# Re-timing of the output-phase weight preparation: branch and output weight pieces placed on the GateS/SiluS cadence, and unit preparation shifted by a constant

A Trainium2 kernel in Tile, reviewed for correctness before it was run.

## The reference

~~~python
import math
import jax
import jax.numpy as jnp
from jax import lax
import numpy as np
D_MODEL = 1024
BATCH = 1
SEQ = 2048
DEPTH = 1
HEAD_DIM = 64
A_Q_HEADS = 8
A_KV_HEADS = 2
A_WINDOW = 128
B_GROUPS = ((128, 1), (512, 4), (2048, 16))
B_HEADS_PER_GROUP = 8
A_WIDTH = A_Q_HEADS * HEAD_DIM
B_WIDTH = B_HEADS_PER_GROUP * HEAD_DIM
N_BRANCHES = 2
N_BUCKETS = 32
MAX_DISTANCE = 1024
REL_HEADS = A_Q_HEADS + len(B_GROUPS) * B_HEADS_PER_GROUP
PROJ_SIZES = (A_WIDTH, A_KV_HEADS * HEAD_DIM, A_KV_HEADS * HEAD_DIM,
              len(B_GROUPS) * B_WIDTH, len(B_GROUPS) * B_WIDTH, len(B_GROUPS) * B_WIDTH,
              A_WIDTH, B_WIDTH, N_BRANCHES * D_MODEL)
IN_WIDTH = sum(PROJ_SIZES)
EPS = 1e-6
NEG_INF = -1e30
kernel_name = "hybrid_gated_window_dilated_attention_block"
def rms_norm(x, gain):
    xf = x.astype(jnp.float32)
    y = xf * lax.rsqrt(jnp.mean(xf * xf, axis=-1, keepdims=True) + EPS)
    return (y * gain.astype(jnp.float32)).astype(x.dtype)
def t5_bucket(rel):
    half = N_BUCKETS // 2
    max_exact = half // 2
    ret = (rel > 0).astype(jnp.int32) * half
    n = jnp.abs(rel)
    nf = jnp.maximum(n, max_exact).astype(jnp.float32)
    large = max_exact + (jnp.log(nf / max_exact) / math.log(MAX_DISTANCE / max_exact)
                         * (half - max_exact)).astype(jnp.int32)
    large = jnp.minimum(large, half - 1)
    return ret + jnp.where(n < max_exact, n, large)
def banded_attention(q, k, v, half_window, stride, bias_table, sink):
    bsz, L, H, dh = q.shape
    KV = k.shape[2]
    G = H // KV
    blk = half_window
    nb = -(-L // blk)
    Lp = nb * blk
    pad = Lp - L
    qb = jnp.pad(q, ((0, 0), (0, pad), (0, 0), (0, 0))).reshape(bsz, nb, blk, KV, G, dh)
    def windows(t):
        tp = jnp.pad(t, ((0, 0), (blk, blk + pad), (0, 0), (0, 0))).reshape(bsz, nb + 2, blk, KV, dh)
        return jnp.concatenate([tp[:, :-2], tp[:, 1:-1], tp[:, 2:]], axis=2)
    kw = windows(k)
    vw = windows(v)
    scores = jnp.einsum('bnqkgd,bnmkd->bkgnqm', qb, kw).astype(jnp.float32)
    qi = jnp.arange(blk)
    mi = jnp.arange(3 * blk)
    rel = mi[None, :] - blk - qi[:, None]
    bias = bias_table[t5_bucket(rel * stride)]
    bias = bias.transpose(2, 0, 1).reshape(KV, G, 1, blk, 3 * blk).astype(jnp.float32)
    blocks = jnp.arange(nb)[:, None, None] * blk
    qpos = blocks + qi[None, :, None]
    kpos = blocks - blk + mi[None, None, :]
    valid = (kpos >= 0) & (kpos < L) & (jnp.abs(kpos - qpos) <= half_window)
    logits = jnp.where(valid, scores + bias, NEG_INF)
    lse = jax.nn.logsumexp(logits, axis=-1)
    if sink is not None:
        lse = jnp.logaddexp(lse, sink.astype(jnp.float32).reshape(KV, G, 1, 1))
    probs = jnp.exp(logits - lse[..., None])
    out = jnp.einsum('bkgnqm,bnmkd->bnqkgd', probs.astype(v.dtype), vw)
    out = out.reshape(bsz, Lp, H, dh)[:, :L]
    lse = lse.transpose(0, 3, 4, 1, 2).reshape(bsz, Lp, H)[:, :L]
    return out, lse
def dilated_group(q, k, v, window, dilation, bias_table):
    bsz, S, H, dh = q.shape
    L = S // dilation
    def to_sub(t):
        return t.reshape(bsz, L, dilation, H, dh).transpose(0, 2, 1, 3, 4).reshape(bsz * dilation, L, H, dh)
    out, lse = banded_attention(to_sub(q), to_sub(k), to_sub(v), window // (2 * dilation),
                                dilation, bias_table, None)
    out = out.reshape(bsz, dilation, L, H, dh).transpose(0, 2, 1, 3, 4).reshape(bsz, S, H, dh)
    lse = lse.reshape(bsz, dilation, L, H).transpose(0, 2, 1, 3).reshape(bsz, S, H)
    return out, lse
def head_rms_norm(t, gain):
    return rms_norm(t, gain)
def setup_inputs(seed: int = 0) -> dict:
    key = jax.random.key(seed)
    ks = jax.random.split(key, 16)
    f32 = jnp.float32
    x = jax.random.normal(ks[0], (BATCH, SEQ, D_MODEL), f32)
    norm_gain = 1.0 + 0.02 * jax.random.normal(ks[1], (DEPTH, D_MODEL), f32)
    w_in = jax.random.normal(ks[2], (DEPTH, D_MODEL, IN_WIDTH), f32) * D_MODEL ** -0.5
    q_norm_a = 1.0 + 0.02 * jax.random.normal(ks[3], (DEPTH, HEAD_DIM), f32)
    k_norm_a = 1.0 + 0.02 * jax.random.normal(ks[4], (DEPTH, HEAD_DIM), f32)
    q_norm_b = 1.0 + 0.02 * jax.random.normal(ks[5], (DEPTH, HEAD_DIM), f32)
    k_norm_b = 1.0 + 0.02 * jax.random.normal(ks[6], (DEPTH, HEAD_DIM), f32)
    sink_a = 0.5 * jax.random.normal(ks[7], (DEPTH, A_Q_HEADS), f32)
    rel_bias = 0.5 * jax.random.normal(ks[8], (N_BUCKETS, REL_HEADS), f32)
    w_branch_a = jax.random.normal(ks[9], (DEPTH, A_WIDTH, D_MODEL), f32) * A_WIDTH ** -0.5
    w_branch_b = jax.random.normal(ks[10], (DEPTH, B_WIDTH, D_MODEL), f32) * B_WIDTH ** -0.5
    b_merge = 0.1 * jax.random.normal(ks[11], (DEPTH, N_BRANCHES, D_MODEL), f32)
    w_out = jax.random.normal(ks[12], (DEPTH, D_MODEL, D_MODEL), f32) * D_MODEL ** -0.5
    return {"x": x, "norm_gain": norm_gain, "w_in": w_in, "q_norm_a": q_norm_a,
            "k_norm_a": k_norm_a, "q_norm_b": q_norm_b, "k_norm_b": k_norm_b,
            "sink_a": sink_a, "rel_bias": rel_bias, "w_branch_a": w_branch_a,
            "w_branch_b": w_branch_b, "b_merge": b_merge, "w_out": w_out}
def reference(x, norm_gain, w_in, q_norm_a, k_norm_a, q_norm_b, k_norm_b, sink_a,
              rel_bias, w_branch_a, w_branch_b, b_merge, w_out):
    bsz, S, D = x.shape
    n_groups = len(B_GROUPS)
    scale = HEAD_DIM ** -0.5
    split_idx = [int(i) for i in np.cumsum(PROJ_SIZES)[:-1]]
    for layer in range(DEPTH):
        h = rms_norm(x, norm_gain[layer])
        proj = h @ w_in[layer]
        qa, ka, va, qb, kb, vb, ga, gb, mg = jnp.split(proj, split_idx, axis=-1)
        qa = head_rms_norm(qa.reshape(bsz, S, A_Q_HEADS, HEAD_DIM), q_norm_a[layer]) * scale
        ka = head_rms_norm(ka.reshape(bsz, S, A_KV_HEADS, HEAD_DIM), k_norm_a[layer])
        va = va.reshape(bsz, S, A_KV_HEADS, HEAD_DIM)
        ya, _ = banded_attention(qa, ka, va, A_WINDOW, 1, rel_bias[:, :A_Q_HEADS], sink_a[layer])
        ya = ya.reshape(bsz, S, A_WIDTH) * jax.nn.silu(ga)
        qb = head_rms_norm(qb.reshape(bsz, S, n_groups, B_HEADS_PER_GROUP, HEAD_DIM), q_norm_b[layer]) * scale
        kb = head_rms_norm(kb.reshape(bsz, S, n_groups, B_HEADS_PER_GROUP, HEAD_DIM), k_norm_b[layer])
        vb = vb.reshape(bsz, S, n_groups, B_HEADS_PER_GROUP, HEAD_DIM)
        outs = []
        lses = []
        for g, (window, dilation) in enumerate(B_GROUPS):
            c0 = A_Q_HEADS + g * B_HEADS_PER_GROUP
            o, l = dilated_group(qb[:, :, g], kb[:, :, g], vb[:, :, g], window, dilation,
                                 rel_bias[:, c0:c0 + B_HEADS_PER_GROUP])
            outs.append(o)
            lses.append(l)
        alpha = jax.nn.softmax(jnp.stack(lses, axis=0), axis=0)
        yb = jnp.sum(alpha[..., None].astype(x.dtype) * jnp.stack(outs, axis=0), axis=0)
        yb = yb.reshape(bsz, S, B_WIDTH) * jax.nn.silu(gb)
        br_a = ya @ w_branch_a[layer]
        br_b = yb @ w_branch_b[layer]
        gates = jax.nn.sigmoid(mg.reshape(bsz, S, N_BRANCHES, D).astype(jnp.float32)
                               + b_merge[layer].astype(jnp.float32)).astype(x.dtype)
        merged = gates[:, :, 0] * br_a + gates[:, :, 1] * br_b
        x = x + merged @ w_out[layer]
    return x
_drawn_inputs = setup_inputs
def setup_inputs(seed=0):
    import zlib
    import numpy as np
    out = dict(_drawn_inputs(seed))
    spreads = {}
    factors = {'norm_gain': 8.0,
     'q_norm_a': 8.0,
     'k_norm_a': 8.0,
     'q_norm_b': 8.0,
     'k_norm_b': 8.0,
     'sink_a': 8.0,
     'rel_bias': 3.027,
     'b_merge': 8.0}
    for name, (base, spread) in spreads.items():
        noise = np.random.default_rng([zlib.crc32(name.encode()), seed]).standard_normal(out[name].shape)
        drawn = base * np.exp(spread * noise) if base else spread * noise
        out[name] = jnp.asarray(drawn.astype(out[name].dtype))
    for name, factor in factors.items():
        out[name] = (out[name] * factor).astype(out[name].dtype)
    return out
~~~

## The kernel before

This version passed the check below.

Parts that the change does not touch are left out, as marked.

~~~python
from contextlib import ExitStack
import heapq
import numpy as np
import concourse.bass as bass
import concourse.tile as tile
from concourse import mybir
from concourse.masks import make_identity
F32 = mybir.dt.float32
F16 = mybir.dt.float16
I32 = mybir.dt.int32
AF = mybir.ActivationFunctionType
OP = mybir.AluOpType
AX = mybir.AxisListType
PSUM = bass.MemoryType.PSUM
DRAM = bass.MemoryType.DRAM
S = 2048
D = 1024
NT = S // 128
NCH = D // 128
HD = 64
EPS = 1e-6
DIL = (1, 4, 16)
QKE = 2.0 ** -22
PSC = 2.0 ** 14
VSC = 2.0 ** -16
SX = 2.0 ** 8
SE = S + 256
NG = 12
def unit_order():
    us = [("A", 0, 0)]
    for p in range(4):
        us.append(("B", p, 1))
        if p == 0:
            us.append(("A", 1, 0))
        us.append(("B", p, 2))
        us.append(("B", p, 0))
    return us
UNITS = unit_order()
NU = len(UNITS)
NPAIR = 8 * NU
EVAC = (0.015, 0.025, 0.11)
NORM = (0.028, 0.14, 0.324, 0.63, 0.748, 0.908, 0.972, 1.155, 1.24)
LS = 2.899
LAGS = {'A': (-0.03, 0, 0.017, 0.142, 0.274, 0.354, 0.434), 'B': (-0.156, -0.001, 0.06, 0.2, 0.32, 0.456, 0.556)}
LV = {'A': 1.065, 'B': 1.829}
OUT = 0.007
A_MERGE = (0.085, 0.224, 0.51, 0.59, 1.398, 0.699)
B_MERGE = (-0.037, 0.133, 0.333, 0.507, 0.665, 0.991)
Y_PART = (-0.02, 0.571, 0.797, 0.981, 1.031)
GATE = (-0.062, 0.084, 0.255)
W_STEP = (0.1, 0.6, 1.9, 0.445, 4.186, 0.117, 0.301)
W_MAX = (3.542, 3.596)
G_PREP = (5.907,)
N_PREP = (5.948, 6.756, 7.277)
Y_MAX = (0.02, 0.445, 0.485)
S_AT = (0.2, 44.0)
P_AT, P_STEP, PS, Y_AT, WS, WF = 100.0, 13.0, .9, 11.3, 2.0, .3
Y_S = 4.0
M_AT = {0: (1.0, (5.0, 6.6, 8.2, 9.8, 11.4, 13.0, 14.6)), 1: (1.0, (6.5, 8.7, 10.9, 13.1, 15.3, 17.5, 19.7)),
        7: (.7, (3.5, 5.4, 7.3, 9.2, 11.1, 13.5, 26.4))}
X_SQ = (5.098, 1.401, 9.651, 2.051)
X_CH = (9.3, 2.65, 1.024, 0.955, 1.155, 1.305)
X_ST = (1.3, 0.179)
X_G = (7.5, 15.282, 45.87)
X_GP = (2.1, 5.694, 7.094, 7.694, 8.894, 10.194)
X_GS = 6.5
X_W = (14.0, 38.0, 48.0, 1.1, 4.8, 5.2, 6.3, 0.6, 50.255)
X_TH = (0.8, 2.173, 3.5)
XT_BUFS = 14
KQ_BUFS = 6
VT_BUFS = 10
PT_BUFS = 4
N_BIAS_A = 384
N_BIAS_B = 256
def block_kernel(tc, x, w_units, w_gate, w_mrg, w_out, w_bra, w_brk, gain, qkg, sink, bias_a, bias_b, b_merge, out):
    nc = tc.nc
    V = nc.vector
    A = nc.scalar
    G = nc.gpsimd
    T = nc.tensor
    es = ExitStack()
    cst = es.enter_context(tc.tile_pool(name="cst", bufs=1))
    xs = ExitStack()
    xp = xs.enter_context(tc.tile_pool(name="xp", bufs=1, side="right"))
    wps = ExitStack()
    wp = wps.enter_context(tc.tile_pool(name="wp", bufs=2, side="right"))
    sm = es.enter_context(tc.tile_pool(name="sm", bufs=4))
    us = es.enter_context(tc.tile_pool(name="us", bufs=1))
    ubuf = us.tile([128, 192], F32, name="ubuf")
    ucount = [0]
    def ucol():
        ucount[0] += 1
        return ubuf[:, ucount[0] - 1:ucount[0]]
    dr = es.enter_context(tc.tile_pool(name="dr", bufs=1, space=DRAM))
    done = set()
    idf = cst.tile([128, 128], F32, name="idf")
    make_identity(nc, idf[:])
    ones = cst.tile([128, 128], F32, name="ones")
    G.memset(ones[:], 1.0)
    XH = xp.tile([128, NCH, SE], F16, name="XH")
    XL = xp.tile([128, NCH, SE], F16, name="XL")
    gp2, gi2 = [], []
    def pow2(mx, name):
        m = sm.tile([128, 1], F32, name="pw_m")
        V.tensor_scalar(m[:], mx, 2.0 ** -14, None, OP.max)
        p = sm.tile([128, 1], F32, name="pw_p")
        V.tensor_scalar(p[:].bitcast(I32), m[:].bitcast(I32), 0x7F800000, None, OP.bitwise_and)
        r = sm.tile([128, 1], F32, name="pw_r")
        V.reciprocal(r[:], p[:])
        s = ucol()
        inv = ucol()
        V.tensor_scalar(s[:], r[:], 2.0 ** 14, None, OP.mult)
        V.tensor_scalar(inv[:], p[:], 2.0 ** -14, None, OP.mult)
        return s, inv
    wtiles = {}
    def raw_tile():
        return wp.tile([128, NCH, 384], F32, name="wraw", bufs=1)
    wfull = {}
    def split_tiles(u):
        wfull[u] = [wp.tile([128, 3584], F16, name=f"w{k}") for k in "hl"]
        return [t[:, :3072].rearrange("p (a b) -> p a b", b=384) for t in wfull[u]]
    def w_load(u, parts=(0, 1, 2, 3)):
        if u not in wtiles:
            wtiles[u] = [raw_tile()]
        raw = wtiles[u][0]
        src, n = (w_units[u], 384) if u < NU else (w_mrg[u - NU], 256)
        for i in parts:
            nc.sync.dma_start(out=raw[:, 2 * i:2 * i + 2, :n], in_=src[:, 2 * i:2 * i + 2, :])
    held = [False, True]
    def norm_sum(sq, n=4):
        if held[0]:
            return None
        held[0] = held[1]
        ps = norm_bank[0]()
        T.matmul(ps[:, 0:n], lhsT=ones[:], rhs=sq, start=True, stop=True)
        return ps[:, 0:n]
    def norm_pow(ps):
        held[0] = False
        m = sm.tile([128, 1], F32, name="wm1")
        V.tensor_reduce(m[:], ps, AX.X, OP.add)
        V.tensor_scalar(m[:], m[:], 2.0 ** -28, None, OP.max)
        p = sm.tile([128, 1], F32, name="pw_p")
        V.tensor_scalar(p[:].bitcast(I32), m[:].bitcast(I32), -0.5, float(0x5F3759DF), OP.mult, OP.add)
        V.tensor_scalar(p[:].bitcast(I32), p[:].bitcast(I32), 0x7F800000, None, OP.bitwise_and)
        s = ucol()
        inv = ucol()
        V.tensor_scalar(s[:], p[:], 2.0 ** 14, None, OP.mult)
        V.reciprocal(inv[:], s[:])
        return s, inv
    def w_square(u, i):
        raw = wtiles[u][0]
        if i == 0:
            wtiles[u] += split_tiles(u) + [sm.tile([128, 4], F32, name="wsq")]
        n = 384 if u < NU else 256
        c = slice(2 * i, 2 * i + 2)
        A.activation(wtiles[u][2][:, c, :n], raw[:, c, :n], AF.Square, accum_out=wtiles[u][3][:, i:i + 1])
    def w_sum(u):
        ps = norm_sum(wtiles[u][3][:])
        if ps is None:
            return False
        wtiles[u][3] = ps
    def w_pow(u):
        raw, wh, wl, ps = wtiles[u]
        s, inv = norm_pow(ps)
        wtiles[u] = [raw, s, inv, wh, wl]
    def w_hi(u, i):
        n = 384 if u < NU else 256
        raw, s, inv, wh, wl = wtiles[u]
        c = slice(2 * i, 2 * i + 2)
        A.activation(wh[:, c, :n], raw[:, c, :n], AF.Copy, scale=s[:])
    def w_lo(u, i):
        n = 384 if u < NU else 256
        raw, s, inv, wh, wl = wtiles[u]
        c = slice(2 * i, 2 * i + 2)
        V.scalar_tensor_tensor(wl[:, c, :n], raw[:, c, :n], s[:], wh[:, c, :n], OP.mult, OP.subtract)
        if i == 3:
            done.add(("w", u))
    def w_scale(u):
        for i in range(4):
            w_gain(u, i)
            w_square(u, i)
        for f in (w_sum, w_pow):
            f(u)
    def w_split(u):
        for i in range(4):
            w_hi(u, i)
            w_lo(u, i)
    def rs_guess(a, n):
        y = sm.tile([128, 10], F32, name="rs_y")
        A.activation(y[:, :n], a, AF.Ln)
        A.activation(y[:, :n], y[:, :n], AF.Exp, scale=-0.5)
        return y[:, :n]
    def rs_newton(a, yv, r, n, pool):
        t = sm.tile([128, 10], F32, name="rs_t")
        tv = t[:, :n]
        if pool:
            G.tensor_tensor(tv, yv, yv, OP.mult)
            G.tensor_tensor(tv, tv, a, OP.mult)
            G.tensor_scalar(tv, tv, -0.5, 1.5, OP.mult, OP.add)
            G.tensor_tensor(r, tv, yv, OP.mult)
        else:
            V.tensor_tensor(tv, yv, yv, OP.mult)
            V.scalar_tensor_tensor(tv, tv, -0.5, a, OP.mult, OP.mult)
            V.scalar_tensor_tensor(r, tv, 1.5, yv, OP.add, OP.mult)
    zd = [dr.tile([2, S, 132], F32, name=f"zd{p}") for p in range(4)]
    ytd = dr.tile([8, 128, S], F32, name="ytd")
    gtd = [dr.tile([128, S], F32, name=f"gtd{c}") for c in range(2)]
    mgd = dr.tile([2, 8, 128, S], F32, name="mgd")
    ymx = us.tile([128, 32], F32, name="ymx")
# ... lines 210 to 212 left out
    gp = gps.enter_context(tc.tile_pool(name="gp", bufs=1, side="right"))
    pj_p = main.enter_context(tc.tile_pool(name="pj", bufs=2, space=PSUM))
    s_p = main.enter_context(tc.tile_pool(name="sp", bufs=3, space=PSUM))
    pt_p = main.enter_context(tc.tile_pool(name="pt", bufs=1, space=PSUM))
    norm_bank = [lambda: pt_p.tile([128, 512], F32, name="pt")]
    pv_p = main.enter_context(tc.tile_pool(name="pv", bufs=2, space=PSUM))
# ... lines 219 to 234 left out
    def g_load(c, raw=None):
        if raw is None:
            raw = sp0.tile([128, NCH, 128], F32, name="graw", bufs=2)[:]
        nc.sync.dma_start(out=raw, in_=w_gate[c])
        gw[c] = [raw]
    def g_square(c):
        gh = sp0.tile([128, NCH, 128], F16, name="gh", bufs=2)
        gl = sp0.tile([128, NCH, 128], F16, name="gl", bufs=2)
        sq = sm.tile([128, 1], F32, name="gsq")
# ... lines 244 to 263 left out
    def g_step(c, q):
        assert ("g", c) in done
        gh, gl, ih = gw[c][:3]
        ps = pj_p.tile([128, 512], F32, name="pj")
        return tproj_list(ps, gh, gl, 0, q), gate_steps(ps, c, q, ih, None)
    def gate_steps(ps, c, q, ih, m):
        th = []
        def tanh():
            th.append(gp.tile([128, 512], F32, name="yo", bufs=3))
# ... lines 273 to 307 left out
    sp0 = st.enter_context(tc.tile_pool(name="sp0", bufs=1))
    qg = sp0.tile([128, 4, HD], F32, name="qg")
    snk = cst.tile([128, 8], F32, name="snk")
    nsnk = cst.tile([128, 8], F32, name="nsnk")
    bmt = cst.tile([128, 16], F32, name="bmt")
    GT, ISIG, NSIG = [], [], []
    bmh = cst.tile([128, 16], F32, name="bmh")
    xts, xss, xps = {}, {}, {}
    def x_load(t):
        xts[t] = sp0.tile([128, D], F32, name="xt", bufs=XT_BUFS)
# ... lines 318 to 327 left out
    def x_square(t):
        g = groups[t]
        if t == g[0]:
            xss[g] = [sm.tile([128, 4], F32, name="xss")]
        jk = sp0.tile([128, D], F16, name="jk")
# ... lines 333 to 337 left out
    def x_newton(g):
        ss, y = xss[g]
        xss[g] = sm.tile([128, 4], F32, name="xr")
# ... lines 341 to 344 left out
    gb = sp0.tile([128, D], F32, name="gb")
    def gain_load():
        nc.sync.dma_start(out=gb[:], in_=gain.broadcast_to([128, D]))
    def gain_scale():
        m = sm.tile([128, 1], F32, name="gm")
# ... lines 350 to 356 left out
    def x_turn(t, h):
        xps[t, h] = ps = s_p.tile([128, 4, 128], F32, name="s")
# ... lines 359 to 369 left out
    def head_gain(b):
        g = cst.tile([128, HD], F32, name=f"g{b}")
        V.scalar_tensor_tensor(g[:], qg[:, 2 * b, :], -(HD ** -0.5), qg[:, 2 * b + 1, :], OP.mult, OP.mult)
        m = sm.tile([128, 1], F32, name="gm")
# ... lines 374 to 430 left out
    for q in range(4):
        ready = ready_time(4 * q + 3) + .1
        pos = max(pos, ready)
        until(pos)
        assert all(("x", t, h) in done for t in range(4 * q, 4 * q + 4) for h in range(2))
# ... lines 436 to 443 left out
    wk = main.enter_context(tc.tile_pool(name="wk", bufs=2, reuse_waits="tile"))
    bp = main.enter_context(tc.tile_pool(name="bp", bufs=1, reuse_waits="tile"))
    def xclass(X, g, r):
        return X[:].rearrange("p c (j d) -> p c d j", d=DIL[g])[:, :, r, :]
    class Unit:
        def __init__(self, u):
# ... lines 450 to 463 left out
            if self.kind == "A" or self.g == 0:
                self.nm = us.tile([128, NT, self.nq], F32, name=f"nm{self.kind}", bufs=2)
        def scales(self):
            s, inv = wtiles[self.u][1:3]
            sig = sm.tile([128, 1], F32, name="sig")
# ... lines 469 to 475 left out
        def bias_load(self):
            big = self.u % 2 == 0
            b = bp.tile([128, 4, N_BIAS_A] if big else [128, 4, 128], F32, name=f"b{self.u % 2}")
# ... lines 479 to 489 left out
    class Pair:
# ... lines 491 to 494 left out
        def matmuls(self, i):
            un, (r, c) = self.un, self.subsets[i]
            self.ps[i] = ps = pj_p.tile([128, 512], F32, name="pj")
# ... lines 498 to 514 left out
        def evac_qk(self, i):
            if i == 0:
                self.rw = wk.tile([128, 640], F32, name="rw")
            n = self.nh * HD
            A.activation(self.rw[:, n * i:n * i + n], self.ps[i][:, :n], AF.Copy)
        def v_hi(self, i):
# ... lines 521 to 524 left out
            if un.shift and self.subsets[i][1] == 0:
                vt = wk.tile([128, 2, 130], F16, name="vw", bufs=4)
            else:
                vt = wk.tile([128, 2, 130], F16, name="vt", bufs=VT_BUFS)
# ... lines 529 to 536 left out
        def square(self):
            n = 2 * self.nh * HD
            self.sp = wk.tile([128, 2, 6, 2, HD], F16, name="spl")
            self.sq = self.sp[:].rearrange("p a b c d -> p (a b c d)").bitcast(F32)
            A.activation(self.sq[:, :n], self.rw[:, :n], AF.Square)
        def stats(self):
            n = 2 * self.nh
            ss = sm.tile([128, 10], F32, name="qss")
# ... lines 545 to 547 left out
        def newton(self):
            n = 2 * self.nh
            self.rr = sm.tile([128, 10], F32, name="qr")
# ... lines 551 to 572 left out
        def turn(self):
            for i, s in enumerate(self.subsets):
                if self.un.shift and s[1] == 0:
                    kq = wk.tile([128, 6, 128], F16, name="kq0", bufs=3)
                else:
                    kq = wk.tile([128, 6, 128], F16, name="kq", bufs=KQ_BUFS)
                nc.sync.dma_start_transpose(out=kq[:], in_=self.sp[:, i].rearrange("p a b c -> p (a b c)"))
                self.un.kq[s] = kq
    class Item:
# ... lines 582 to 610 left out
        def room(self):
            un, W, w = self.un, self.W, self.width
            pr = wk.tile([128, 768], F32, name="pr")
# ... lines 614 to 618 left out
        def logits(self):
            un = self.un
            q = un.kq[(self.r, self.i)]
            if un.kind == "A":
                self.sv = [s_p.tile([128, 512], F32, name="s")[:, :self.W] for _ in range(2)]
            else:
                t = s_p.tile([128, 512], F32, name="s")
# ... lines 626 to 641 left out
        def maxima(self):
            un, W = self.un, self.W
            if not (un.kind == "A" or un.g == 0):
                self.z = wk.tile([128, 2, 66], F32, name="z", bufs=6)
# ... lines 646 to 654 left out
        def hi(self):
            n = 2 * len(self.segs)
            self.sp = wk.tile([128, 1536], F16, name="p2", bufs=3)[:, :256 * n]
# ... lines 658 to 661 left out
        def turn(self):
            n = 2 * len(self.segs)
            pt = wk.tile([128, 1536], F16, name="pt16", bufs=PT_BUFS)[:, :256 * n]
# ... lines 665 to 667 left out
        def values(self):
            un, n = self.un, len(self.segs)
            self.po = pv_p.tile([128, 2, 72], F32, name="pv")
# ... lines 671 to 676 left out
        def z_load(self):
            un, q = self.un, self.i // 2
            assert all(("z", un.idx, g, r, i) in done for g in (1, 2) for r in range(DIL[g]) for i in range(16 // DIL[g]))
            un.t[q] = zz = wk.tile([128, 3, 2, 2, 66], F32, name="zz")
# ... lines 681 to 684 left out
        def out(self, T0):
            un = self.un
            if un.kind == "A":
                q, b = divmod(self.i, 4)
                if q not in un.t:
                    un.t[q] = wk.tile([128, 4, 4, 66], F32, name="zz")
# ... lines 691 to 707 left out
    class YPart:
        def __init__(self, chunk, q, y):
            self.chunk, self.q, self.y = chunk, q, y
        def load(self):
            self.o = gp.tile([128, 512], F32, name="yo", bufs=3)
# ... lines 713 to 721 left out
        def turn(self):
# ... lines 723 to 725 left out
            self.ps = pt_p.tile([128, 512], F32, name="pt")
# ... lines 727 to 742 left out
        def max1(self):
            self.m = sm.tile([128, 1], F32, name="ym")
# ... lines 745 to 753 left out
    def a_merge(t, un, za, q):
# ... lines 755 to 757 left out
        n2, e1, e2 = (sm.tile(sh, F32, name=f"am_{k}", bufs=2) for k in "nef")
        sd = sm.tile(sh, F32, name="am_sd", bufs=2)
# ... lines 760 to 771 left out
        def product(c):
            y = wk.tile([128, 4, 2, HD], F32, name="ya")
# ... lines 774 to 780 left out
    def b_merge_q(t, un, zz, q):
# ... lines 782 to 786 left out
        mn, sd = (sm.tile(s1, F32, name=f"bm_{k}", bufs=2) for k in "ns")
        e, ed = (sm.tile([128, 3, 2, 2], F32, name=f"bm_{k}", bufs=2) for k in "ed")
# ... lines 789 to 807 left out
        def sums():
            if q % 2 == 0:
                un.y = wk.tile([128, 4, 128], F32, name="ya")
# ... lines 811 to 817 left out
    psq = us.tile([128, 16], F32, name="psq")
# ... lines 819 to 844 left out
    def mg_step(dc, q, k):
        ps = pj_p.tile([128, 512], F32, name="pj")
# ... lines 847 to 912 left out
    PROD = (("A11", 0), ("S1", 2), ("A12", 1), ("S2", 0), ("S4", 2), ("S3", 0), ("A22", 0))
    MM, MM1 = 2.59, 1.335
    tl = ExitStack()
    ps_p = tl.enter_context(tc.tile_pool(name="fps", bufs=8, space=PSUM, reuse_waits="tile"))
    held[1] = False
    norm_bank[0] = lambda: ps_p.tile([128, 512], F32, name="fps")
    tp = tl.enter_context(tc.tile_pool(name="tp", bufs=7, reuse_waits="tile"))
    sp4 = tl.enter_context(tc.tile_pool(name="sp4", bufs=2, reuse_waits="tile"))
    def big(k):
        return sp4.tile([128, 8192], F16, name=f"big{k}")
    SH, SL = ([big(k)[:].rearrange("p (j c n) -> p j c n", j=4, c=4) for _ in range(2)] for k in "hl")
    t3s = ExitStack()
    t3p = t3s.enter_context(tc.tile_pool(name="t3p", bufs=7, reuse_waits="tile"))
    def t2():
        return tp.tile([128, 512], F32, name="t2")
    def r2():
        return tp.tile([128, 512], F32, name="r2", bufs=3)
    def t3():
        return t3p.tile([128, 512], F32, name="t3")
    def t4():
        return t3p.tile([128, 512], F32, name="t4", bufs=3)
    def bank():
        return ps_p.tile([128, 512], F32, name="fps")
    (sb, ib), (so, io) = (scales[k] for k in "bo")
    ysg, yig, msc, bnd, i_o = (ucol() for _ in range(5))
    def y_scale():
        m = sm.tile([128, 1], F32, name="ym")
# ... lines 940 to 978 left out
    SJ = {"S1": 0, "S2": 1, "S3": 2, "S4": 3}
    def xform(f, lo, ch, q):
        X = (XH, XL)[lo]
# ... lines 982 to 998 left out
    def w_ready(dc, b, n):
        u = NU + dc
        def square(i):
            raw = wtiles[u][0]
            if i == 0:
                wtiles[u].append(sm.tile([128, 4], F32, name="wsq"))
# ... lines 1005 to 1019 left out
    def s_prep(dc, b):
# ... lines 1021 to 1040 left out
        for k, i in enumerate((0, 1, 2, 3, 4, 5, 6)):
            at(b + .3 + WS * k, hi, i)
            at(b + 1.1 + WS * k, lo, i)
    def std_prep(dc, b):
        u = NU + dc
# ... lines 1046 to 1061 left out
            self.dc, self.k, self.q, self.n, self.mm_us = dc, k, q, 1, 5.18
        def mm(self, i):
            w = wtiles[NU + self.dc]
            self.ps = bank()
            return tproj_list(self.ps, w[3], w[4], 128 * self.k, self.q)
        def after(self, i):
            t = t2()
            m_gate(t[:], self.ps[:], self.dc, self.k, std_im(self.dc), 512 * self.q, .2)
    class Seven:
        def mm(self, i):
            k = PROD[i][1]
            if i < 3:
                self.b[k] = bank()
            return self.matmuls(i, self.b[k], i < 3)
        def after(self, i):
            b, r = self.b, self.r
            if i == 0:
                self.copy(0, b[0])
            elif i == 1:
                self.copy(2, b[2])
            elif i == 2:
                self.sum(0, b[1])
            elif i == 3:
                self.copy(1, b[0])
            elif i == 4:
                self.sum(1, b[2])
            elif i == 5:
                self.sum(2, b[0])
            else:
                self.last(b[0])
        def copy(self, j, b):
            self.r[j] = r2() if j == 2 else t2()
            at(now[0] + .2, lambda: A.activation(self.r[j][:], b[:], AF.Copy, scale=self.scale()))
        def sum(self, j, b):
            r = self.r[j]
            self.add(r, b)
            self.out(j, r, 1.0)
        def scale(self):
            return 1.0
        def add(self, r, b):
            at(now[0] + .2, lambda: V.tensor_tensor(r[:], b[:], r[:], OP.add))
    class GateS(Seven):
        n, mm_us = 7, MM
        def __init__(self, dc, q):
            self.dc, self.q, self.b, self.r = dc, q, {}, {}
        def matmuls(self, i, ps, fresh):
            wh, wl = wtiles[NU + self.dc, "forms"]
            f = PROD[i][0]
            out = []
            for ch in range(4):
                for w, lo in ((wh, 0), (wh, 1), (wl, 0)):
                    k = len(out)
                    out.append(lambda w=w, lo=lo, ch=ch, k=k: T.matmul(
                        ps[:], lhsT=w[:, i, ch, :], rhs=xform(f, lo, ch, self.q),
                        start=(fresh and k == 0), stop=(k == 11), skip_group_check=True))
            return out
        def out(self, j, r, d):
            m_gate(r[:], r[:], self.dc, min(j, 1), wtiles[NU + self.dc, "im"],
                   512 * self.q + 1024 * (j == 2), d)
        def last(self, b):
            t = t2()
            m_gate(t[:], b[:], self.dc, 0, wtiles[NU + self.dc, "im"], 512 * self.q + 1024, .2)
    class SiluS(GateS):
        def __init__(self, g, q):
            super().__init__(8 + g, q)
            self.c0 = 2 + 2 * g
        def scale(self):
            return wtiles[NU + self.dc, "im"][:]
        def add(self, r, b):
            at(now[0] + .2, lambda: V.scalar_tensor_tensor(r[:], b[:], self.scale(), r[:], OP.mult, OP.add))
        def silu(self, src, n, t0, d, own):
            im = wtiles[NU + self.dc, "im"]
            c, k = self.c0 + n, 4 * (self.c0 + n) + t0 // 512
            y, th = t2(), t2()
            g = th
            nc.sync.dma_start(out=y[:], in_=ytd[c, :, t0:t0 + 512])
            if own:
                at(now[0] + d, lambda: A.activation(th[:], src[:], AF.Tanh))
                at(now[0] + d + .8, lambda: V.scalar_tensor_tensor(src[:], th[:], 1.0, src[:], OP.add, OP.mult))
                at(now[0] + d + 1.6, lambda: G.tensor_tensor(y[:], src[:], y[:], OP.mult))
                at(now[0] + d + 6.4, lambda: V.tensor_reduce(ymx[:, k:k + 1], y[:], AX.X, OP.max,
                                                             apply_absolute_value=True))
                at(now[0] + d + 7.0, lambda: nc.sync.dma_start(out=ytd[c, :, t0:t0 + 512], in_=y[:]))
                return
            at(now[0] + d, lambda: A.activation(th[:], src[:], AF.Tanh, scale=im[:]))
            at(now[0] + d + .8, lambda: V.scalar_tensor_tensor(g[:], th[:], 1.0, src[:], OP.add, OP.mult))
            at(now[0] + d + 1.6, lambda: V.scalar_tensor_tensor(y[:], g[:], im[:], y[:], OP.mult, OP.mult))
            at(now[0] + d + 2.4, lambda: V.tensor_reduce(ymx[:, k:k + 1], y[:], AX.X, OP.max,
                                                         apply_absolute_value=True))
            at(now[0] + d + 2.5, lambda: nc.sync.dma_start(out=ytd[c, :, t0:t0 + 512], in_=y[:]))
        def out(self, j, r, d):
            self.silu(r, min(j, 1), 512 * self.q + 1024 * (j == 2), d, True)
        def last(self, b):
            self.silu(b, 0, 512 * self.q + 1024, .2, False)
    pos = [0.0]
    def emit(g, i):
        until(pos[0])
        mm = g.mm(i)
        us = g.mm_us
        for k, m in enumerate(mm):
            until(pos[0] + us * k / len(mm))
            m()
        pos[0] += us
        until(pos[0])
        now[0] = pos[0]
        g.after(i)
    pending = []
    def late():
        if pending:
            emit(*pending.pop(0))
    def run(g):
        emit(g, 0)
        if g.n == 1:
            late()
            return
        emit(g, 1)
        late()
        emit(g, 2)
        emit(g, 3)
        late()
        emit(g, 4)
        pending.extend(((g, 5), (g, 6)))
    def run_g(g):
        emit(g, 0)
        late()
        if g.n == 1:
            return
        for i in range(1, 6):
            emit(g, i)
        pending.append((g, 6))
    def flush():
        while pending:
            pos[0] += .3
            late()
    for q in range(2):
        for ch in range(4):
            for d, f in s_build(q, ch):
                at(S_AT[q] + 8.8 * ch + .62 * d, f)
    SEQ = ((8, 0), (8, 1), (3, 0), (3, 1), (9, 0), (9, 1), (4, 0), (4, 1), (10, 0), (10, 1),
           (5, 0), (5, 1), (6, 0), (6, 1))
    GR = 18.13
    first = 16 * 5.18
    w_ready(2, .5, 21.0)
    std_prep(2, 23.0)
    ready = 31.0
    for dc, free in ((8, -2.3), (3, 0), (9, 2), (4, 4), (10, 6), (5, 8), (6, 10)):
        b = max(first + GR * free + (WF if free > 0 else .3), ready + 22.0)
        w_ready(dc, ready, b - 2.5)
        s_prep(dc, b)
        ready = b + 1.2 + 7 * WS
    b = max(ready, first + GR * 11)
    w_ready(7, b, b + 21)
    std_prep(7, b + 23.0)
    ym = []
    at(first + GR * Y_AT, lambda: ym.append(y_scale()))
    at(first + GR * Y_AT + 4, lambda: ym.append(norm_sum(ym[0][:], 1)))
    at(first + GR * Y_AT + 5, lambda: y_scales(ym[1]))
    wbd = dr.tile([2, 2, 128, 7168], F16, name="wbd")
    wod = dr.tile([128, 7, 2, 4, 512], F16, name="wod")
    def piece(j, m, b):
        raw, r = [], []
        k, c = divmod(j, 2)
        sc = sb if j < 4 else so
        def tile():
            return t3p.tile([128, 256], F32, name="pc", bufs=7)
        def load():
            for h in range(2):
                for n in range(2):
                    t = tile()
                    cs = slice(512 * n + 256 * m, 512 * n + 256 * m + 256)
                    src = w_brk[k, h, c, :, cs] if j < 4 else w_out[n, :, 4 * h + j - 4, 256 * m:256 * m + 256]
                    nc.sync.dma_start(out=t[:], in_=src)
                    raw.append(t[:])
        def sums():
            r.append(w_sums(*raw, lambda t: t[:], tile))
        def place(x, i):
            return (XH, XL)[x][:, i, S:SE]
        def store(x, a, e):
            o = 512 * c + 256 * m
            d = (wbd[k, x].rearrange("p (i o) -> p i o", i=7)[:, a:e, o:o + 256] if j < 4
                 else wod[:, a:e, x, j - 4, 256 * m:256 * m + 256])
            nc.sync.dma_start(out=d, in_=(XH, XL)[x][:, a:e, S:SE])
        def hi(i):
            A.activation(place(0, i), r[0][0][i], AF.Copy, scale=sc[:])
        def lo(i):
            V.scalar_tensor_tensor(place(1, i), r[0][0][i], sc[:], place(0, i), OP.mult, OP.subtract)
        at(b - 5.0, load)
        at(b, sums)
        for f in range(4):
            at(b + .01 + .8 * f, lambda f=f: r[0][1][f]())
        for i in range(7):
            at(b + .9 + PS * i, hi, i)
            at(b + 1.9 + PS * i, lo, i)
        for a, e in ((0, 4), (4, 7)):
            for x in range(2):
                at(b + 1.9 + PS * (e - 1) + 1.0 + .1 * x, store, x, a, e)
    for j in range(16):
        piece(j // 2, j % 2, P_AT + P_STEP * j)
    WB = [None, None]
    def wbf(k, x):
        return WB[k][x][:, :7168].rearrange("p (f c m n) -> p f c m n", f=7, c=2, m=4)
    def wb_load(k):
        if WB[k] is None:
            WB[k] = [big(x) for x in "hl"]
        for a, b in ((0, 4), (4, 7)):
            for x in range(2):
                nc.sync.dma_start(out=WB[k][x][:, 1024 * a:1024 * b], in_=wbd[k, x, :, 1024 * a:1024 * b])
    at(first + GR * 13 + 8.5, wb_load, 0)
    for dc in (1, 2):
        for q in range(4):
            for k in range(2):
                run_g(Std(dc, k, q))
    until(pos[0])
    t3s.close()
    t3s = ExitStack()
    t3p = t3s.enter_context(tc.tile_pool(name="t3q", bufs=1, reuse_waits="tile"))
    for dc, q in SEQ:
        run_g(GateS(dc, q) if dc < 8 else SiluS(dc - 8, q))
    run_g(Std(7, 0, 0))
    run_g(Std(7, 1, 0))
    until(pos[0])
    t3s.close()
    yp = tl.enter_context(tc.tile_pool(name="yp", bufs=8, reuse_waits="tile"))
    WB[1] = [big(x) for x in "hl"]
    yf, gt, mf = {}, {}, {}
    def y_build(s, k, b, b0=None):
        r = {}
        def load():
            r[0] = y = [WB[k][h][:, 7168:].bitcast(F32).rearrange("p (c t) -> p c t", c=4) for h in range(2)]
            for h in range(2):
                t0 = 128 * s + 1024 * h
                nc.sync.dma_start(out=y[h], in_=ytd[4 * k:4 * k + 4, :, t0:t0 + 128].rearrange("c p t -> p c t"))
        def sums(n):
            if n == 0:
                y = r[0]
                a11, a12, a21, a22 = y[0][:, 0:2], y[0][:, 2:4], y[1][:, 0:2], y[1][:, 2:4]
                u, v = (t2()[:].rearrange("p (s c n) -> p s c n", s=2, c=2) for _ in range(2))
                r[1] = (a11, u[:, 0], a12, u[:, 1], v[:, 1], v[:, 0], a22)
                r[2] = ((u[:, 0], a21, a22, OP.add), (u[:, 1], u[:, 0], a11, OP.subtract),
                        (v[:, 1], a12, u[:, 1], OP.subtract), (v[:, 0], a11, a21, OP.subtract))
            o, a, b, op = r[2][n]
            V.tensor_tensor(o, a, b, op)
        def hi(i):
            yf[s, k, i] = f = yp.tile([128, 2, 2, 128], F16, name=f"y{k}")
            A.activation(f[:, 0], r[1][i], AF.Copy, scale=ysg[:])
        def lo(i):
            f = yf[s, k, i]
            V.scalar_tensor_tensor(f[:, 1], r[1][i], ysg[:], f[:, 0], OP.mult, OP.subtract)
        at(b if b0 is None else b0, load)
        for n in range(4):
            at(b + Y_S + .4 * n, sums, n)
        for n, i in enumerate((0, 1, 2, 3, 4, 5, 6)):
            at(b + Y_S + .9 + .7 * n, hi, i)
            at(b + Y_S + 1.7 + .7 * n, lo, i)
    y_build(0, 0, pos[0])
    y_build(0, 1, pos[0] + 8.0, pos[0] + .01)
    until(pos[0] + .02)
    wb_load(1)
    p = pos[0]
    for q in range(1, 4):
        for k in range(2):
            run_g(Std(7, k, q))
    y_build(1, 0, pos[0] + 6.0, p + 20.0)
    y_build(1, 1, pos[0] + 14.0, p + 20.1)
    until(pos[0])
    wps.close()
    xs.close()
    rt = ExitStack()
    rp = rt.enter_context(tc.tile_pool(name="rp", bufs=1, side="right", reuse_waits="tile"))
    WO = rp.tile([128, 7, 2, 4, 512], F16, name="WO")
    def wo_load(i):
        nc.sync.dma_start(out=WO[:, i], in_=wod[:, i])
    def g_tiles(s, k):
        for h in range(2):
            for d in range(2):
                gt[s, k, h, d] = t = rp.tile([128, 4, 128], F32, name="g", bufs=16)
                t0 = 128 * s + 1024 * h
                nc.sync.dma_start(out=t[:], in_=mgd[k, 4 * d:4 * d + 4, :, t0:t0 + 128].rearrange("c p t -> p c t"))
    class Branch(Seven):
        n, mm_us = 7, MM1
        def __init__(self, s, k):
            self.s, self.k, self.b, self.r = s, k, {}, {}
        def matmuls(self, i, ps, fresh):
            w, y = [wbf(self.k, x) for x in range(2)], yf[self.s, self.k, i]
            out = []
            for p in range(4):
                for c in range(2):
                    for wl, yl in ((0, 0), (0, 1), (1, 0)):
                        n = len(out)
                        out.append(lambda p=p, c=c, wl=wl, yl=yl, n=n: T.matmul(
                            ps[:, 128 * p:128 * p + 128], lhsT=w[wl][:, i, c, p, :], rhs=y[:, yl, c, :],
                            start=(fresh and n == 0), stop=(n == 23), skip_group_check=True))
            return out
        def g(self, h, d):
            return gt[self.s, self.k, h, d][:].rearrange("p c t -> p (c t)")
        def out(self, j, r, d):
            g = self.g(*((0, 0), (0, 1), (1, 1))[j])
            at(now[0] + d, lambda: G.tensor_tensor(g, g, r[:], OP.mult))
            if self.k:
                self.merge(*((0, 0), (0, 1), (1, 1))[j], d + 2.6)
        def merge(self, h, d, t):
            a = gt[self.s, 0, h, d][:].rearrange("p c t -> p (c t)")
            b = self.g(h, d)
            at(now[0] + t, lambda: V.tensor_tensor(a, a, b, OP.add))
        def last(self, b):
            g = self.g(1, 0)
            at(now[0] + .2, lambda: V.tensor_tensor(g, b[:], g, OP.mult))
            if self.k:
                self.merge(1, 0, 1.0)
                m_build(self.s, now[0])
    def m_build(s, b):
        r = {}
        def sums(n):
            if n == 0:
                a11, a12, a21, a22 = (gt[s, 0, h, d][:] for h in range(2) for d in range(2))
                s1, s2, s3, s4_ = (gt[s, 1, h, d][:] for h in range(2) for d in range(2))
                r[1] = (a11, s1, a12, s2, s4_, s3, a22)
                r[2] = ((s1, a21, a22, OP.add), (s2, s1, a11, OP.subtract),
                        (s4_, a12, s2, OP.subtract), (s3, a11, a21, OP.subtract))
            o, a, b, op = r[2][n]
            V.tensor_tensor(o, a, b, op)
        def hi(i):
            mf[s, i] = f = rp.tile([128, 2, 4, 128], F16, name="mf", bufs=8)
            A.activation(f[:, 0], r[1][i], AF.Copy, scale=msc[:])
        def lo(i):
            f = mf[s, i]
            V.scalar_tensor_tensor(f[:, 1], r[1][i], msc[:], f[:, 0], OP.mult, OP.subtract)
        d, e = M_AT[s if s in (0, 7) else 1]
        for n in range(4):
            at(b + 2.6 + d * n, sums, n)
        for i in range(7):
            at(b + e[i], hi, i)
            at(b + e[i] + 1.0, lo, i)
    class Out(Seven):
        n, mm_us = 7, MM
        def __init__(self, s):
            self.s, self.b, self.r, self.x = s, {}, {}, {}
        def load(self, hn):
            for h, n in hn:
                self.x[h, n] = t = rp.tile([128, 512], F32, name="xr", bufs=6)
                t0 = 128 * self.s + 1024 * h
                nc.sync.dma_start(out=t[:], in_=x[t0:t0 + 128, 512 * n:512 * n + 512])
        def matmuls(self, i, ps, fresh):
# ... lines 1405 to 1502 left out
_INS = ["x", "w_units", "w_gate", "w_mrg", "w_out", "w_bra", "w_brk", "gain", "qkg", "sink", "bias_a", "bias_b", "b_merge"]
def kernel(**inputs):
# ... lines 1505 to 1508 left out
    for name, a in zip(_INS, _layout(**{k: np.asarray(v) for k, v in inputs.items()})):
        a = np.ascontiguousarray(a)
        arrays[f"in_{name}_dram"] = a
        args.append(nc.dram_tensor(f"in_{name}_dram", a.shape, mybir.dt.from_np(a.dtype), kind="ExternalInput").ap())
    args.append(nc.dram_tensor("out_0_dram", (S, D), F32, kind="ExternalOutput").ap())
# ... lines 1514 to 1518 left out
~~~

## The change

The sixteen pieces that build the seven-product forms of `w_brk` and `w_out` no longer run at a fixed spacing of 13 us from time 100. They are tied to the cadence of the `SEQ` groups, two per pair of groups at offsets `P_AT`, so that their ACT, DVE and DMA work falls between the gate evacuations. The last two pieces have no pair of their own and go into the final pair at offsets `P_LATE`. The chain of gate weight preparation starts `R8` = 3 us later to make room.

~~~diff
--- before.py
+++ after.py
@@ -53,9 +53,9 @@
 G_PREP = (5.907,)
 N_PREP = (5.948, 6.756, 7.277)
 Y_MAX = (0.02, 0.445, 0.485)
 S_AT = (0.2, 44.0)
-P_AT, P_STEP, PS, Y_AT, WS, WF = 100.0, 13.0, .9, 11.3, 2.0, .3
+P_AT, P_LATE, R8, PS, Y_AT, WS, WF = (17.0, 27.0), (10.0, 20.0), 3.0, .9, 11.3, 2.0, .3
 Y_S = 4.0
 M_AT = {0: (1.0, (5.0, 6.6, 8.2, 9.8, 11.4, 13.0, 14.6)), 1: (1.0, (6.5, 8.7, 10.9, 13.1, 15.3, 17.5, 19.7)),
         7: (.7, (3.5, 5.4, 7.3, 9.2, 11.1, 13.5, 26.4))}
 X_SQ = (5.098, 1.401, 9.651, 2.051)
@@ -1203,8 +1203,9 @@
     first = 16 * 5.18
     w_ready(2, .5, 21.0)
     std_prep(2, 23.0)
     ready = 31.0
+    ready += R8
     for dc, free in ((8, -2.3), (3, 0), (9, 2), (4, 4), (10, 6), (5, 8), (6, 10)):
         b = max(first + GR * free + (WF if free > 0 else .3), ready + 22.0)
         w_ready(dc, ready, b - 2.5)
         s_prep(dc, b)
@@ -1255,9 +1256,9 @@
         for a, e in ((0, 4), (4, 7)):
             for x in range(2):
                 at(b + 1.9 + PS * (e - 1) + 1.0 + .1 * x, store, x, a, e)
     for j in range(16):
-        piece(j // 2, j % 2, P_AT + P_STEP * j)
+        piece(j // 2, j % 2, first + GR * (j - j % 2) + P_AT[j % 2] if j < 14 else first + GR * 12 + P_LATE[j % 2])
     WB = [None, None]
     def wbf(k, x):
         return WB[k][x][:, :7168].rearrange("p (f c m n) -> p f c m n", f=7, c=2, m=4)
     def wb_load(k):
~~~

## The check

The check is the build for the chip, then a run in the instruction-level simulator with its race detector on. The run must end, and the outputs must be finite and agree with the reference within bounds. The ways it can end:

A. it passes
B. a data race: two accesses to the same memory (SBUF, PSUM or DRAM) that nothing orders, a PSUM bank conflict among them
C. a semaphore race: a wait that different increments can meet, or an increment or clear that is not ordered with a wait and can change what the wait sees
D. deadlock or hang: instructions wait on each other for ever, whether the build finds the cycle, the simulator stops, or the run times out
E. NaN or inf turns up in an output or on the way
F. wrong values: finite, but they differ from the reference by more than the check allows
G. a read of memory that was never written or still holds another tile's data, or an access out of bounds
H. the build refuses the kernel: no space, an operand or instruction that the hardware rules do not allow, or a check of the builder such as low-precision accumulation
I. the chip stops the program with an error

## The review, before the run

**What the numbers become.** `first` = 16 × 5.18 = 82.88 and `GR` = 18.13.
- Pieces 0 to 11 land at 99.88, 109.88, 136.14, 146.14 and so on.
- Pieces 12 and 13 land at 300.44 + 17 and + 27, that is 317.44 and 327.44.
- Pieces 14 and 15 use the same base, `GR * 12`, with `P_LATE`: 310.44 and 320.44.
- The order in the last pair is therefore 14, 12, 15, 13, with gaps of 7, 3 and 7 us. The old spacing was 13 everywhere.

**Slots of tag `pc` (least trusted).** `tile()` gives `bufs=7`. One piece loads four raw tiles at `b - 5.0`, and `w_sums` at `b` gets `tile` for more.
- The seven forms are seven live operands, read by `hi`/`lo`. Four inputs plus at least three new tiles fill all seven slots.
- With 10 us inside a normal pair, the next load is at b+5. The previous piece's sums end at b+2.41, so its new tiles already have slots. The loads only wait for releases, which is safe.
- In the last pair the first writes come in this order: loads of 14 at 305.44, sums of 14 from 310.45, loads of 12 at 312.44, loads of 15 at 315.44, sums of 12 from 317.45.
- After piece 14 drains, piece 12's raw tiles hold four slots and piece 15's first three loads hold the other three.
- Piece 15's fourth load needs a raw tile of piece 12 to be released. Each of those tiles is read by a sum, or by an operation that depends on a sum, whose output is a new `pc` tile.
- Those new tiles come after piece 15's fourth load in tag order, and no slot is free for them anyway.
- Overwriting a raw tile in place does not help. Three of the four sums still need new tiles, and no raw tile is finished without one of them. This is a closed cycle.

**The staging columns `XH/XL[:, i, S:SE]`.** Every piece shares them.
- Piece 12 writes `hi(0)` at 318.34 and stores rows 0–3 at 323.04.
- Piece 15 writes `hi(0)` at 321.34 and `hi(1)` at 322.24, before that store is issued.
- Tile would honour that program order, and `wod` for piece 12 would hold piece 15's data. With more `pc` slots the result would be wrong values, so this is a second, later fault.
- Pieces 14 and 12 are safe: the stores at 316.04 and 318.74 precede `hi(0)` at 318.34 and `hi(4)` at 321.94 respectively.

**Checked and found safe.**
- `R8`: the `s_prep` starts become 56, 93.2, 130.4, 167.6, 204.8, 242 and 279.2. The forms finish about 15 us later, ahead of their groups; `dc` 6 is done by 294.4 and used at 297.85.
- `std_prep(7)` moves to 317.4 and its first use is at 334.11. The gap of 16.7 us is close to the 18.4 us that `std_prep(2, 23.0)` has before 41.44.
- `wb_load(0)` at 327.07 reads `wbd[0]`, which pieces 0 to 3 finish by about 154.5.
- Pieces 4 to 7, for `wbd[1]`, are stored long before `wb_load(1)`.
- The last store, of piece 13, is at about 335.8. The pool closes after `until(pos[0])` at 347.06, and no load precedes 82.88, so `t3p` is always the `t3q` pool.
- PSUM banks, matmul start flags, dtypes and scales are unchanged. Tile orders the DRAM and SBUF accesses, so no race is expected.

The build should stop on the slot cycle before any value is computed.

A 5%, B 1%, C 1%, D 78%, E 1%, F 11%, G 1%, H 2%, I 0%.

Forecast: D

## The result

The version deadlocked.

~~~text
DeadlockException: Deadlock detected!
Tile pc_27353 (needed by I-27354, InstDMACopy from kernel.py::1234) is waiting for a slot of tag 'pc' (without tag= or offset=, a tile's tag is its name) of pool 't3q' (bufs=7); all of that tag's slots are held by pc_27293, pc_27295, pc_27297, pc_27328, pc_27329, pc_27349, pc_27351.
If the tiles on a line above must be live at the same time, raise bufs= for their tag or give some of them another tag.
  line 1515, in kernel: with tile.TileContext(nc, schedule_with_timeline_sim=True) as tc:
~~~

## The repair

A later version passed the same check. Against the failing version:

~~~diff
--- before.py
+++ after.py
@@ -48,19 +48,19 @@
 B_MERGE = (-0.037, 0.133, 0.333, 0.507, 0.665, 0.991)
 Y_PART = (-0.02, 0.571, 0.797, 0.981, 1.031)
 GATE = (-0.062, 0.084, 0.255)
 W_STEP = (0.1, 0.6, 1.9, 0.445, 4.186, 0.117, 0.301)
 W_MAX = (3.542, 3.596)
 G_PREP = (5.907,)
 N_PREP = (5.948, 6.756, 7.277)
 Y_MAX = (0.02, 0.445, 0.485)
 S_AT = (0.2, 44.0)
-P_AT, P_LATE, R8, PS, Y_AT, WS, WF = (17.0, 27.0), (10.0, 20.0), 3.0, .9, 11.3, 2.0, .3
+P_AT, P_LATE, R8, PS, Y_AT, WS, WF = (17.0, 27.0), (1.0, 11.0, 21.0, 31.0), 3.0, .9, 11.3, 2.0, .3
 Y_S = 4.0
 M_AT = {0: (1.0, (5.0, 6.6, 8.2, 9.8, 11.4, 13.0, 14.6)), 1: (1.0, (6.5, 8.7, 10.9, 13.1, 15.3, 17.5, 19.7)),
         7: (.7, (3.5, 5.4, 7.3, 9.2, 11.1, 13.5, 26.4))}
 X_SQ = (5.098, 1.401, 9.651, 2.051)
 X_CH = (9.3, 2.65, 1.024, 0.955, 1.155, 1.305)
 X_ST = (1.3, 0.179)
 X_G = (7.5, 15.282, 45.87)
 X_GP = (2.1, 5.694, 7.094, 7.694, 8.894, 10.194)
 X_GS = 6.5
@@ -1251,19 +1251,19 @@
         for f in range(4):
             at(b + .01 + .8 * f, lambda f=f: r[0][1][f]())
         for i in range(7):
             at(b + .9 + PS * i, hi, i)
             at(b + 1.9 + PS * i, lo, i)
         for a, e in ((0, 4), (4, 7)):
             for x in range(2):
                 at(b + 1.9 + PS * (e - 1) + 1.0 + .1 * x, store, x, a, e)
     for j in range(16):
-        piece(j // 2, j % 2, first + GR * (j - j % 2) + P_AT[j % 2] if j < 14 else first + GR * 12 + P_LATE[j % 2])
+        piece(j // 2, j % 2, first + GR * (j - j % 2) + P_AT[j % 2] if j < 12 else first + GR * 12 + P_LATE[j - 12])
     WB = [None, None]
     def wbf(k, x):
         return WB[k][x][:, :7168].rearrange("p (f c m n) -> p f c m n", f=7, c=2, m=4)
     def wb_load(k):
         if WB[k] is None:
             WB[k] = [big(x) for x in "hl"]
         for a, b in ((0, 4), (4, 7)):
             for x in range(2):
                 nc.sync.dma_start(out=WB[k][x][:, 1024 * a:1024 * b], in_=wbd[k, x, :, 1024 * a:1024 * b])
~~~

## Which parts matter

Each of these was run through the same check:

- only the part of the repair at lines 57 to 57 (from `P_AT, P_LATE, R8, PS, Y_AT, WS, WF = (17.0, 27.0), (10.0, 20.0), 3.0, `) of the failing version: deadlocked, as before
- only the part of the repair at lines 1260 to 1260 (from `piece(j // 2, j % 2, first + GR * (j - j % 2) + P_AT[j % 2] if j < 14 `) of the failing version: was refused by the build ("IndexError: tuple index out of range /   line 1516, in kernel: block_kernel(tc, *args) /   line 1260, in block_kernel: piece(j // 2, j % 2, first + GR * (j - j % 2) + P_AT[j % 2] if j < 12 else first + GR * 12 + P_LATE[j - 12])")

## Why

**The lines.** `piece(...)` with `if j < 14 else first + GR * 12 + P_LATE[j % 2]` puts four pieces on the base 82.88 + 18.13 × 12 = 300.44. Pieces 12 and 13 get 317.44 and 327.44 from `P_AT`. Pieces 14 and 15 get 310.44 and 320.44 from `P_LATE`. The code order is 14, 12, 15, 13 with gaps of 7, 3 and 7 us, where 13 us stood before.

**Why a gap can be too small.** A piece loads at `b - 5.0`, and its four sums run at b + .01, .81, 1.61 and 2.41. If the next piece follows 7 us later, its loads fall at b + 2.0, before the fourth sum. Any gap below 7.41 us does this. The gaps of 10 us in the regular cadence put the loads at b + 5.

**Waiter and holders in code order.** Line 1234 is the load DMA in `piece`.
- Each trip of that loop makes one tile and one DMA, so its numbers step by two. 27349, 27351 and the waiting 27353 are trips one to three of one load. An earlier trip could not have been released before that piece's sums.
- 27293, 27295 and 27297 step by two as well: three of the four raw tiles of an earlier load.
- 27328 and 27329 are adjacent, so no DMA lies between them. The only other use of `tile` shown is `w_sums(..., tile)`.

So three raw tiles and two sum tiles of an earlier piece hold five slots, and the first two loads of the next piece hold the other two. The third load waits.

This fits piece 14 as holder and piece 12 as waiter: loads of 14 at 305.44, its sums from 310.45, loads of 12 at 312.44, fourth sum of 14 at 312.85. Were the waiter in piece 15, all four raw tiles of piece 12 would stand just before it in the list, and they do not. Piece 13 would come only after eight raw tiles of 12 and 15 had to share seven slots.

**How it closes.** Any new `pc` tile that the fourth sum writes stands behind all four loads of piece 12 in the tag's order. On this reading, the first two of those loads have slots and the third waits for a release from piece 14. `w_sums` is left out, so which operation keeps each of the five tiles is not shown.

**The repair.** `P_LATE[j - 12]` for `j >= 12`, with offsets (1.0, 11.0, 21.0, 31.0), gives 301.44, 311.44, 321.44 and 331.44, in order and 10 us apart. Every load then follows the previous piece's sums.

Both lines are needed.
- The new `j - 12` line alone runs off the two-entry tuple with an IndexError.
- The new tuple alone puts 14, 15, 12 and 13 at 301.44, 311.44, 317.44 and 327.44, and it deadlocked. Its only short gap is 6 us, from 15 to 12, with the loads of 12 at b + 1.0 among the sums of 15. So the 3 us gap is not needed for a deadlock.

This cures the overlap without touching `bufs=7`, though it leaves the ring dependent on the spacing. The later version that passed keeps the failing version's values of `R8` and `P_AT`, so neither value causes the fault by itself.

**Not settled.** Whether more `pc` slots would build is not run. By the times in the code, piece 15's `hi(0)` at 321.34 would then precede piece 12's store of rows 0 to 3 at 323.04, in the same `XH/XL[:, i, S:SE]` columns.

## On a chip

The build stops before any program for the chip exists, so this fault can do no harm there; that rests on the tool message. If more slots let it build (not run), the code's times say piece 15 would overwrite staged rows of piece 12 before they are stored, which would be wrong data on a chip too.

## The review in hindsight

The forecast was right, and so was the cause: four pieces squeezed into the last pair and a cycle in the `pc` ring. The step that decided it was turning the offsets into times, which gave the order 14, 12, 15, 13 with gaps of 7, 3 and 7.

The exact place was off. The review expected piece 15's fourth load to wait behind four raw tiles of piece 12. The tool shows a third load waiting behind three raw and two sum tiles, which fits piece 12 waiting on piece 14.

The slip is in "After piece 14 drains, piece 12's raw tiles hold four slots". It took for granted that piece 14 drains. The review had both numbers: sums end at b + 2.41, which is 312.85 for piece 14, and the loads of 12 stand at 312.44. Comparing them would have shown the earlier overlap. The run with the new tuple alone, which has no 3 us gap, deadlocked too, which is in line with this.

The staging overlap of pieces 12 and 15 was correctly kept as a second, later fault; no run reached it.

## What to carry to other kernels

When work that shares a ring of slots is moved to new times, list every user's start in order and find the smallest gap, above all where a formula changes branch at the end of a loop. Compare that gap with the span, within one user, from its first write to the last write that may need a new tile: here the early load to the fourth sum spans 7.41 us, and a schedule with gaps of 7, 3 and 7 and one with a gap of 6 deadlocked where 10 passed. Where an index expression and the tuple it reads change together, check the tuple's length against every index.
